# A change to a kernel

A Trainium2 kernel in raw Bass. Each change is traced through the code before it is run; then its result is given, and at the end why.

## The inputs

From the reference program:

~~~python
D_MODEL = 1024
BATCH = 1
SEQ = 256
DEPTH = 2
F32 = jnp.float32
PLE_DIM = 256
EPS = 1e-6
NEG = -1e30
TINY = 1e-30
SSD_W = D_MODEL
SSD_HEAD_DIM = 64
SSD_H = SSD_W // SSD_HEAD_DIM
SSD_G = 2
SSD_HG = SSD_H // SSD_G
SSD_N = 128
SSD_CONV = 5
SSD_XBC = SSD_W + 2 * SSD_G * SSD_N
SSD_CHUNK = 64
HG_W = D_MODEL
HG_HEAD_DIM = 128
HG_H = HG_W // HG_HEAD_DIM
HG_CHUNK = 16
ML_W = D_MODEL
ML_HEAD_DIM = 128
ML_H = ML_W // ML_HEAD_DIM
ML_CHUNK = 64
N_BRANCH = 3
D_FF = 2816
FFN_CONV = 3
IN_SIZES = (SSD_W, SSD_XBC, 2 * SSD_H,
            HG_W, 2 * HG_W, HG_W, HG_W,
            ML_W, ML_W, ML_W, 2 * ML_H, 2 * ML_H, ML_W,
            N_BRANCH * D_MODEL)
N_IN = sum(IN_SIZES)
DEPTH_2 = 1
MIX_WIDTH = D_MODEL
ATTN_WIDTH = MIX_WIDTH // 2
POOL_WIDTH = MIX_WIDTH - ATTN_WIDTH
N_DIFF_HEADS = 4
DIFF_HEAD_DIM = ATTN_WIDTH // (2 * N_DIFF_HEADS)
DIFF_VALUE_DIM = 2 * DIFF_HEAD_DIM
ROT_DIM = DIFF_HEAD_DIM // 4
ROPE_THETA = 500000.0
Q_BLOCK = 128
TOP_K_IN_GROUP = 2
def setup_inputs(seed=0):
    out = dict(first_inputs(seed))
    for name, value in second_inputs(seed + 1).items():
        if name != "x":
            out[name + "_2"] = value
    return out
def setup_inputs(seed=0):
    import zlib
    import numpy as np
    out = dict(_drawn_inputs(seed))
    spreads = {}
    factors = {'ssd_d': 6.849,
     'ssd_norm_g': 3.826,
     'hg_lb_raw': 5.278,
     'hg_norm_g': 6.539,
     'ml_i_bias': 8.0,
     'ml_norm_g': 7.413,
     'norm_ffn_g': 2.998,
     'ffn_conv_b': 3.005,
     'norm1_g_2': 8.0,
     'lambda_q1_2': 8.0,
     'lambda_k1_2': 8.0,
     'lambda_q2_2': 3.501,
     'lambda_k2_2': 8.0,
     'subln_g_2': 8.0,
     'pool_scale_2': 4.29,
     'norm2_g_2': 6.824,
     'b_router_group_2': 8.0,
     'b_router_expert_2': 8.0,
     'final_g_2': 2.957}
    for name, (base, spread) in spreads.items():
        noise = np.random.default_rng([zlib.crc32(name.encode()), seed]).standard_normal(out[name].shape)
        drawn = base * np.exp(spread * noise) if base else spread * noise
        out[name] = jnp.asarray(drawn.astype(out[name].dtype))
    for name, factor in factors.items():
        out[name] = (out[name] * factor).astype(out[name].dtype)
    return out
~~~

## The kernel

This version passes the check below. Parts that the changes do not touch are left out, as marked.

~~~python
from contextlib import ExitStack
import numpy as np
import concourse.bass as bass
from concourse import mybir
F32 = mybir.dt.float32
U32 = mybir.dt.uint32
F32R = mybir.dt.float32r
I32 = mybir.dt.int32
ONE_BITS = 0x3F800000
ALU = mybir.AluOpType
ACT = mybir.ActivationFunctionType
AX_X = mybir.AxisListType.X
P = 128
D = 1024
S = 256
KC = D // P
T = S // P
DEPTH = 2
EPS = 1e-6
NEG = -1e30
TINY = 1e-30
LN_FLOOR = 2.0 ** -60
SSD_H, HG_H, ML_H = 16, 8, 8
SSD_CONV, FFN_CONV = 5, 3
FF = 2816
HG_DELAY = 1
FC = FF // P
UC = 2 * P
UNIT = KC * UC
RING = 4
ERING = 12
E_EARLY = 5
GBANKS = 3
KINDS = (["rows"] + ["z"] * 4 + ["xbc"] * 6 + ["hf"] * 8 + ["hq"] * 4 + ["hi"] * 4 + ["hg"] * 4
# ... lines 35 to 37 left out
OF = {k: KINDS.index(k) for k in dict.fromkeys(KINDS)}
PAIRS1 = 3
ADA1 = len(KINDS)
KINDS = KINDS + ["ada"] * (2 * PAIRS1)
UNITS = len(KINDS)
# ... lines 43 to 55 left out
ORDER = unit_order()
POS = {n: at for at, n in enumerate(ORDER)}
def bank_uses():
    use, out = 0, {}
# ... lines 60 to 75 left out
USE, USES = bank_uses()
EARLY = [n for n, kind in enumerate(KINDS) if kind in ("z", "xbc", "hf", "hq", "hi", "hg")]
MID = [n for n, kind in enumerate(KINDS) if kind in ("gh", "gm", "bh", "bm", "out")][2:]
SPLIT = EARLY + MID + [n for n, kind in enumerate(KINDS) if kind in ("up", "down", "pleg")]
SPLITS = len(SPLIT)
NTH_SPLIT = {n: i for i, n in enumerate(SPLIT)}
assert UNITS % RING == 0 and USES % GBANKS == 0
USES_PER_BANK = USES // GBANKS
PAR = {}
# ... lines 85 to 90 left out
NPAR = _at
CON = {}
# ... lines 93 to 97 left out
NCON = _at
HEADS2, HD2 = 4, 64
GROUPS, PER_GROUP = 4, 8
EXPERTS = GROUPS * PER_GROUP
LAMBDA_INIT = 0.8 - 0.6
ADA_UNITS = 6 * D // UC
PAIRS2 = ADA_UNITS // 2 - DEPTH * PAIRS1
ADA_FIRST = 6
WIN2 = ADA_FIRST
WOUT2 = WIN2 + 8 + 2 * PAIRS2 - ADA_FIRST
ROUTER = WOUT2 + 4
MOE = ROUTER + 1
UNITS2 = MOE + EXPERTS * 6
ALL_UNITS = DEPTH * UNITS + UNITS2
# ... lines 112 to 118 left out
SLOTS = 32
QUARTERS = (0, 32, 64, 96)
# ... lines 121 to 126 left out
WIN_ORDER = (6, 7, 0, 1, 2, 3, 4, 5)
def moe_order():
    out = [(0, j) for j in range(4)]
    for e in range(1, EXPERTS):
        out += [(e, j) for j in range(4)] + [(e - 1, 4), (e - 1, 5)]
    return out + [(EXPERTS - 1, 4), (EXPERTS - 1, 5)]
# ... lines 133 to 160 left out
    def put(name, a):
        c[:, CON[name]:CON[name] + a.shape[1]] = a
# ... lines 163 to 177 left out
    def __init__(self, sem, per_layer, credit=0):
        self.sem, self.per, self.credit = sem, per_layer, credit
    def at(self, lay, n):
        return lay * self.per + (self.credit + n)
class Steps:
    def __init__(self, eng, sem):
        self.eng, self.sem, self.n = eng, sem, 0
    def done(self, ins):
        ins.then_inc(self.sem, 1)
        self.n += 1
    def wait(self, back=0):
        self.eng.wait_ge(self.sem, self.n - back)
def program(nc, stream, par_d, con_d, x_d, par2_d, con2_d, out, upto=None):
    ctx = ExitStack()
    with ctx:
        def sb(name, shape, dt=F32):
            return ctx.enter_context(nc.sbuf_tensor(name, shape, dt))
        def sem(name):
            return ctx.enter_context(nc.semaphore(name))
        with nc.sbuf_tensor("ring", [P, RING, UNIT], F32) as ring, nc.sbuf_tensor("arena", [P, 130, S], F32) as arena:
# ... lines 198 to 206 left out
        with nc.sbuf_tensor("u", [P, KC, S], F32) as u:
# ... lines 208 to 227 left out
        def chunks(at, n):
            return arena[:, at:at + n, :]
        def chunks_r(at, n):
            first = max(a for a in as_r if a <= at)
            return as_r[first][:, at - first:at - first + n, :]
        def flat_r(at, n):
            return chunks_r(at, n).rearrange("p c s -> p (c s)")
        def flat(at, n):
            return arena[:, at:at + n, :].rearrange("p c s -> p (c s)")
        Z, XBC, XTOK, CB = 0, 8, 20, 28
        SE = (32, 35)
        SW = (38, 40, 16, 18)
        SPREAD, MSPREAD = (66, 68, 70, 72), (24, 26, 28, 30)
        HF, HQ, HV, HG, HK, HVT = 42, 58, 66, 74, 82, 98
        HE = (8, 16)
        HATT, HSMALL = 24, 41
        MQ, MK, MO, MERGED = 106, 114, 66, 122
        MVT, ME, MA, HSUM, GH, GM = 32, (51, 54), (82, 85), 98, 88, 8
        HID, FT, PLE, PLG = 8, (98, 100), 42, 50
        WHI, UHI, HIDHI = (58, 66, 74), 82, 102
        WHI1, ULO1 = (106, 114, 122), 90
        WHI2, UHI2, YHHI, YMHI, MGHI = (0, 42, 74), 16, (114, 116, 118, 96), 24, 114
        HLO = 0
        SQ = 106
        Q2, K2, V2, U2, V2T, O2, P2 = 0, 4, 8, 12, 16, 20, 24
        PADA, PADB, EA, WA, WAT, RD = 28, 33, (38, 42), (46, 48), (50, 52), 54
        HIDE, SG2, ROW = (0, 4), 8, 12
        MEMBER, ADA = RD + 3, (60, 62)
        ADA_L = (40, 96, 16)
        UTOK, XE, SGE, HSE, HTE, YE, PK, PKW, WNOW = 0, 8, 12, 14, 16, 18, 20, 21, (22, 23)
        E_AT = {n: 64 + 8 * n for n in range(E_EARLY)} | {n: 24 + 8 * (n - 8) for n in range(8, 11)}
        CON2_AT, PAR2_AT = 114, 121
        banks = [ctx.enter_context(nc.psum_tensor(f"bank{i}", [P, 512], F32)) for i in range(8)]
        G, A = banks[:GBANKS], banks[GBANKS:]
# ... lines 262 to 272 left out
        def high(n):
            return flat_r(high_at(n), KC)
        def high_at(n):
            i = NTH_SPLIT[n]
            if i < len(EARLY):
                return WHI1[i % 3]
            i -= len(EARLY)
            return WHI2[i % 3] if i < len(MID) else WHI[(i - len(MID)) % 3]
        def high_before(n):
            return [m for m in SPLIT if m < n and high_at(m) == high_at(n)][-1:]
        def halves(at, b):
            return chunks(at, 16).rearrange("p (d h) s -> p d (h s)", d=2)[:, :, 4 * b * S:4 * (b + 1) * S]
        def small_f(b):
            return flat((HE[1], MERGED)[b], KC).rearrange("p (d n) -> p d n", d=2)
        def half(x, m, which):
            return x.rearrange("p (n two m) -> p n two m", two=2, m=m)[:, :, which, :]
        def cn(name, a, b):
            return con[:, CON[name] + a:CON[name] + b]
        def pc(name, i=0):
            return par[:, PAR[name] + i:PAR[name] + i + 1]
        def c2(name, a, b):
            at = CON2[name]
            return flat(CON2_AT, 7)[:, at + a:at + b]
        def p2(name, i=0, n=1):
            at = PAR2[name]
            return flat(PAR2_AT, 3)[:, at + i:at + i + n]
        def signal(name, per_layer, credit=0):
            return Signal(sem(name), per_layer, credit)
# ... lines 301 to 333 left out
        SPREADS = (SSD_H + ML_H) // 4
        e_landed += [one.sem for one in (lb_in, lb_exp, nega_exp, sp_abs, sp_ln, rows_ok)]
        E_BASE = [0] * (ERING // 2) + [DEPTH] * (ERING // 2)
# ... lines 337 to 351 left out
        HSTEPS = 18
# ... lines 353 to 403 left out
        gate_ok, hide_ok, y2_fin = sem("expert_gate"), sem("expert_hidden"), sem("x_final")
        utT, utT_cp = sem("u_transposed"), sem("u_by_token_copied")
        r_mem, r_cum, path_ok = sem("route_members"), sem("route_counts"), sem("path_chosen")
        pick_ok, pkw_ok = sem("picks_ready"), sem("weighted_picks_ready")
# ... lines 408 to 412 left out
        def done2(m):
            return unit_done.sem, B2 + m + 1
        def landed2(m):
            return landed[m % RING], 16 * ((B2 + m) // RING + 1)
        def e_slot(m):
            n = m % ERING
            if n in E_AT:
                return flat(E_AT[n], 8)
            return ring[:, (B2 + MOE + (n - E_EARLY if n < 8 else RING - 1)) % RING, :]
        def use2(m):
            if m < WOUT2:
                k = m - WIN2
                return k % GBANKS, UB2 + 1 + k // GBANKS
            return ((2, 5), (0, 4), (1, 5), (2, 6))[m - WOUT2][0], UB2 + ((2, 5), (0, 4), (1, 5), (2, 6))[m - WOUT2][1]
        UB2 = DEPTH * USES_PER_BANK
        PAIR_BANK = ((0, UB2), (1, UB2), (2, UB2), (2, UB2 + 3), (1, UB2 + 4), (2, UB2 + 4))
        def pair2(n):
            return 2 * n if 2 * n < ADA_FIRST else 2 * n + 8
        def q_unit(j):
            return WIN2 + WIN_ORDER.index(j)
        G2 = (UB2 + 5, UB2 + 6, UB2 + 7)
        def evac(lay, unit):
            k = USE[unit]
            s = freed[k % GBANKS]
            return s.sem, s.at(lay, k // GBANKS + 1)
        def last(kind):
            return OF[kind] + KINDS.count(kind) - 1
# ... lines 440 to 549 left out
        SECOND = ("ada", "attn", "dense")
# ... lines 551 to 564 left out
        PAIRS = EXPERTS // 2
        rows_d = nc.dram_tensor("rows_scratch", (SSD_H + ML_H, 2 * S), F32, kind="Internal").ap()
# ... lines 567 to 569 left out
        def _(sp):
# ... lines 571 to 589 left out
            if second:
# ... lines 591 to 594 left out
                with sp.Fori(1, EXPERTS * 6 // ERING) as i:
                    for r in range(ERING):
                        sp.wait_ge(unit_done.sem, i * ERING + (B2 + MOE + r - ERING + 1))
                        sp.dma_start(e_slot(r), stream[i * ERING + (B2 + MOE + r)]).then_inc(e_landed[r], 16)
            if not upto or upto == "dense":
                sp.wait_ge(y2_fin, 2)
                sp.dma_start(out, flat(0, KC)).then_inc(stored, 16)
# ... lines 602 to 632 left out
        def _(pe):
            RHS = {"bs": Z}
            NEED = {"bs": (ys_fin, 1)}
            HILO = {"bm": (YMHI, MO), "out": (MGHI, MERGED)}
            LATE = {OF["bm"]: 4, OF["out"]: 6, OF["pleg"]: 6}
            FIRST = {EARLY[0]: 0, MID[0]: 1, OF["bh"]: 2, OF["bm"]: 3, OF["out"]: 4, OF["up"]: 5, OF["pleg"]: 6}
# ... lines 639 to 752 left out
            def ada_products(w, m, b):
                for k in range(2):
                    for g in range(4):
                        mm = pe.matmul(G[b][32 * g:32 * g + 32, m * UC:(m + 1) * UC],
                                       mod[:, 64 + 2 * g + k:65 + 2 * g + k].broadcast_to([P, 32]), w[:, 2 * g + k, :],
                                       start=(k == 0), stop=(k == 1))
                mm.then_inc(unit_done.sem, 1)
            def ada_columns(n, b, at):
                pe.wait_ge(ada_cp, n + 1)
                for c in range(4):
                    for g in QUARTERS:
                        mm = pe.matmul(G[b][g:g + 32, c:c + 1], flat(at, 2)[:, c * P + g:c * P + g + 32], cn("quarters", 0, 1),
                                       start=True, stop=True)
                mm.then_inc(ada_mm, 1)
            def turn(src, done, lay, wait):
                for q in range(4):
                    for c in range(4):
                        mm = pe.transpose(A[q][:, c * P:(c + 1) * P],
                                          src[:, q % 2 * 4 + c, q // 2 * P:(q // 2 + 1) * P], ident)
                    mm.then_inc(done.sem, 1)
# ... lines 773 to 952 left out
            def norm2(n):
                for c in range(KC):
                    if c % 2 == 0:
                        pe.wait_ge(sq_ready.sem, sq_ready.at(DEPTH, 4 * (n - 1) + c // 2 + 1))
                    mm = pe.matmul(A[4][:, 0:S], ones, arena[:, SQ + c, :], start=(c == 0), stop=(c == KC - 1))
                mm.then_inc(ss_ready.sem, 1)
            def gemm2(m, x):
                b, before = use2(m)
                pe.wait_ge(*landed2(m))
                pe.wait_ge(freed[b].sem, before)
                w = ring[:, m % RING, :].rearrange("p (k m) -> p k m", k=KC)
                for c in range(2):
                    for k in range(KC):
                        if m == WIN2 and c == 0:
                            pe.wait_ge(u_ready.sem, u_ready.at(DEPTH, KC + k + 1))
                        mm = pe.matmul(G[b][:, c * S:(c + 1) * S], w[:, k, c * P:(c + 1) * P], x[:, k, :],
                                       start=(k == 0), stop=(k == KC - 1))
                mm.then_inc(unit_done.sem, 1)
# ... lines 971 to 976 left out
            def ada_pair(n):
                b, before = PAIR_BANK[n]
                pe.wait_ge(freed[b].sem, before)
                for m in range(2):
                    pe.wait_ge(*landed2(pair2(n) + m))
                    ada_products(ring[:, (pair2(n) + m) % RING, :].rearrange("p (k m) -> p k m", k=KC), m, b)
            def ada_cols2(n):
                ada_columns(DEPTH * PAIRS1 + n, PAIR_BANK[n][0], ADA[n % 2])
# ... lines 985 to 991 left out
            ada_pair(2)
            ada_cols2(1)
            norm2(2)
            if upto == "ada":
                return
            for m in range(WIN2, WIN2 + 8):
                gemm2(m, u)
                if m == WIN2:
                    ada_cols2(2)
                if m in (WIN2 + 5, WIN2 + 6):
                    n = m - WIN2 - 5
                    pe.wait_ge(pool_d, 1)
                    if n:
                        pe.wait_ge(pool_fin, 1)
                    for g in (2 * n, 2 * n + 1):
                        mm = pe.matmul(A[4][:, g % 2 * S:g % 2 * S + S], p2("w_pool", g * P, P), arena[:, RD + g, :],
                                       start=True, stop=True)
                    mm.then_inc(pool_mm, 1)
            ada_pair(3)
            for q in range(4):
                b, before = use2(q_unit(q))
                pe.wait_ge(freed[b].sem, before + 1)
                for c in range(2):
                    mm = pe.matmul(A[q][:, c * S:(c + 1) * S], c2("rot", 0, P), arena[:, Q2 + 2 * q + c, :],
                                   start=True, stop=True)
                mm.then_inc(rope_mm, 1)
            for q in range(2):
                b, before = use2(q_unit(4 + q))
                pe.wait_ge(freed[b].sem, before + 1)
            ada_cols2(3)
            pe.wait_ge(rope_ok, 2)
            for i in range(T):
                for c in range(4):
                    mm = pe.transpose(A[i][:, c * P:(c + 1) * P], arena[:, V2 + c, i * P:(i + 1) * P], ident)
                mm.then_inc(v2T, 1)
            ada_pair(4)
            def scores(hd):
                if hd < 2:
                    pe.wait_ge(rope_ok, 4)
                    pe.wait_ge(v2T_cp, 2)
                else:
                    pe.wait_ge(sc_exp, 4 * (hd - 1))
                for i in range(T):
                    for c in range(2):
                        r = slice(64 * c, 64 * c + 64)
                        mm = pe.matmul(A[hd % 2 * 2 + c][:, i * S:(i + 1) * S], arena[r, Q2 + hd, i * P:(i + 1) * P],
                                       arena[r, K2 + hd, :], start=True, stop=True)
                mm.then_inc(sc_ok, 1)
            def values(hd):
                pe.wait_ge(w2_ok, hd + 1)
                if hd:
                    pe.wait_ge(w2T_cp, hd)
                for j in range(T):
                    for i in range(T):
                        mm = pe.transpose(A[4][:, j * S + i * P:j * S + (i + 1) * P],
                                          arena[:, WA[hd % 2] + i, j * P:(j + 1) * P], ident)
                mm.then_inc(w2T, 1)
                pe.wait_ge(w2T_cp, hd + 1)
                for j in range(T):
                    mm = pe.matmul(G[hd // 2][:, hd % 2 * S:hd % 2 * S + S], v2tok[:, j, hd * P:(hd + 1) * P],
                                   arena[:, WAT[hd % 2] + j, :], start=(j == 0), stop=(j == T - 1))
                mm.then_inc(o2_ok, 1)
            scores(0)
            scores(1)
            ada_cols2(4)
            ada_pair(5)
            for hd in range(HEADS2):
                if hd == 0:
                    pe.wait_ge(pool_fin, 2)
                elif hd == 1:
                    ada_cols2(5)
                values(hd)
                if hd + 2 < HEADS2:
                    scores(hd + 2)
            def out_products(m, ks, first, last):
                b, before = use2(m)
                if first:
                    pe.wait_ge(*landed2(m))
                    pe.wait_ge(freed[b].sem, before)
                w = ring[:, m % RING, :].rearrange("p (k m) -> p k m", k=KC)
                for c in range(2):
                    for k in ks:
                        mm = pe.matmul(G[b][:, c * S:(c + 1) * S], w[:, k, c * P:(c + 1) * P], arena[:, O2 + k, :],
                                       start=(first and c == 0 and k == ks[0]), stop=(last and k == ks[-1]), skip_group_check=True)
                if last:
                    mm.then_inc(unit_done.sem, 1)
            pool, heads = range(4, KC), range(4)
            out_products(WOUT2, pool, True, False)
            pe.wait_ge(o2_sq, 1)
            for hd in range(HEADS2):
                mm = pe.matmul(A[hd // 2][:, hd % 2 * S:hd % 2 * S + S], ones, arena[:, SQ + hd, :], start=True, stop=True)
            mm.then_inc(o2_ss, 1)
            for m in (WOUT2 + 1, WOUT2 + 2):
                out_products(m, pool, True, False)
            pe.wait_ge(o2_fin, 1)
            for m in range(WOUT2, WOUT2 + 3):
                out_products(m, heads, False, True)
            gemm2(WOUT2 + 3, chunks(O2, KC))
            norm2(3)
            if upto == "attn":
                return
            pe.wait_ge(*landed2(ROUTER))
            w = ring[:, ROUTER % RING, :].rearrange("p (k m) -> p k m", k=KC)
            for i in range(T):
                o = A[0][:, i * 64:i * 64 + 36]
                for k in range(KC):
                    if i == 0:
                        pe.wait_ge(u_ready.sem, u_ready.at(DEPTH, 2 * KC + k + 1))
                    for g in QUARTERS:
                        pe.matmul(o[g:g + 32], u[:, k, i * P + g:i * P + g + 32], w[:, k, 0:36], start=(k == 0), stop=False,
                                  skip_group_check=True)
                mm = pe.matmul(o, con[0:1, CON["ones"]:CON["ones"] + P], p2("b_route", 0, 36)[0:1], start=False, stop=True,
                               skip_group_check=True)
            mm.then_inc(unit_done.sem, 1)
            for q in range(4):
                for c in range(4):
                    mm = pe.transpose(A[1 + q][:, c * P:(c + 1) * P], u[:, q % 2 * 4 + c, q // 2 * P:(q // 2 + 1) * P], ident)
                mm.then_inc(utT, 1)
            pe.wait_ge(r_mem, 1)
            member = flat(MEMBER, 1)[:, 0:64].rearrange("p (i n) -> p i n", i=T)
            for i in range(T):
                for j in range(T):
                    for g in QUARTERS:
                        pe.matmul(A[0][g:g + 32, 256 + 32 * i:288 + 32 * i], cn("fw", j * S + i * P + g, j * S + i * P + g + 32),
                                  member[:, j], start=(j == 0), stop=(j == T - 1), skip_group_check=True)
            for j in range(T):
                for g in QUARTERS:
                    mm = pe.matmul(A[0][g:g + 32, 320:352], ones[:, g:g + 32], member[:, j], start=(j == 0), stop=(j == T - 1),
                                   skip_group_check=True)
            mm.then_inc(r_cum, 1)
            def spread_row(e):
                pe.wait_ge(wb_free, e + 1)
                pe.wait_ge(r_wT, e + 2)
                pe.matmul(A[4][:, 0:S], ones[0:32, :], arena[0:32, ROW, :], start=True, stop=True).then_inc(wb_mm, 1)
            def dense():
                moe_units((0, 0), 0, None, False)
                pe.wait_ge(r_w, 1)
                pe.wait_ge(utT_cp, 4)
                for i in range(T):
                    mm = pe.transpose(A[1][0:32, i * P:(i + 1) * P], small[:, 128 + 32 * i:160 + 32 * i], ident)
                mm.then_inc(r_T, 1)
                spread_row(0)
                moe_units((0, 4), 1, (0, 0), True)
                spread_row(1)
                with pe.Fori(0, (EXPERTS - 2) // 2) as i:
                    for a in range(2):
                        moe_units((i, 10 + 6 * a), i * 2 + (a + 2), (i * 2 + (a + 1), (a + 1) % 2), False)
                        spread_row(i * 2 + (a + 2))
                moe_units((0, UNITS2 - MOE - 2), None, (EXPERTS - 1, 1), False)
            def pick_tokens(q):
                pe.wait_ge(pick_ok, q + 1)
                if not isinstance(q, int) or q:
                    pe.wait_ge(x_cp, q)
                for c in range(KC):
                    for i in range(T):
                        for g in QUARTERS:
                            mm = pe.matmul(G[1][g:g + 32, c * 2 * SLOTS:(c + 1) * 2 * SLOTS],
                                           utok[:, i, c * P + g:c * P + g + 32], pick2[:, i, :],
                                           start=(i == 0), stop=(i == T - 1), skip_group_check=True)
                mm.then_inc(x_mm, 1)
            def slot_gate_up(i, c):
                r = i * 2
                at = 6 * c - 2 if c or not isinstance(r, int) else 0
                a = c % 2
                pe.wait_ge(x_cp, i + ((c - a) // 2 + 1))
                if c or not isinstance(r, int):
                    pe.wait_ge(hs_ok, r + c)
                for j in range(4):
                    m = at + j
                    pe.wait_ge(e_landed[m % ERING], i * 16 + (16 * (m // ERING + 1) + E_BASE[m % ERING]))
                    w = e_slot(m).rearrange("p (k m) -> p k m", k=2)
                    for k in range(2):
                        for g in QUARTERS:
                            mm = pe.matmul(G[0][g:g + 32, 0:S], xe[:, 2 * j + k, a * SLOTS:(a + 1) * SLOTS],
                                           w[:, k, g * 8:g * 8 + S], start=(j == k == 0), stop=(j == 3 and k == 1),
                                           skip_group_check=True)
                    mm.then_inc(unit_done.sem, 1)
            def slot_turn(i, c):
                r = i * 2
                pe.wait_ge(hs_ok, r + (c + 1))
                pe.wait_ge(pkw_ok, i + (c // 2 + 1))
                if c or not isinstance(r, int):
                    pe.wait_ge(wn_cp, r + c)
                for k in range(T):
                    for g in QUARTERS:
                        pe.matmul(A[4][g:g + 32, S + k * P:S + (k + 1) * P], pickw[:, k, c % 2, :], ident,
                                  start=True, stop=True)
                for n in range(2):
                    for g in QUARTERS:
                        mm = pe.matmul(A[4][g:g + 32, n * 64:(n + 1) * 64], flat(HSE, 1)[0:64, n * P + g:n * P + g + 32],
                                       ident[0:64, 0:64], start=True, stop=True)
                mm.then_inc(ht_mm, 1)
            def slot_down(i, c):
                r = i * 2
                pe.wait_ge(ht_cp, r + (c + 1))
                if c or not isinstance(r, int):
                    pe.wait_ge(ye_cp, r + c)
                for j in range(2):
                    m = (6 * c + 8 if c < EXPERTS - 1 else 6 * c + 4) + j
                    pe.wait_ge(e_landed[m % ERING], i * 16 + (16 * (m // ERING + 1) + E_BASE[m % ERING]))
                    w = e_slot(m).rearrange("p (k m) -> p k m", k=2)
                    for k in range(2):
                        for g in QUARTERS:
                            mm = pe.matmul(G[2][g:g + 32, 0:S], hte[:, k, j, :],
                                           w[:, k, g * 8:g * 8 + S], start=(j == k == 0), stop=(j == 1 and k == 1),
                                           skip_group_check=True)
                    mm.then_inc(unit_done.sem, 1)
            def slot_sum(i, c):
                r = i * 2
                pe.wait_ge(ye_cp, r + (c + 1))
                pe.wait_ge(wn_cp, r + (c + 1))
                start = isinstance(r, int) and c == 0
                for n in range(2):
                    for g in QUARTERS:
                        row = slice(g, g + 32)
                        mm = pe.matmul(A[g // 32][:, n * S:n * S + S], flat(YE, 1)[row, n * P:(n + 1) * P],
                                       arena[row, WNOW[c % 2], :], start=(start and n == 0), stop=False, skip_group_check=True)
                mm.then_inc(s_sum, 1)
            def compact():
                pe.wait_ge(utT_cp, 4)
                pick_tokens(0)
                slot_gate_up(0, 0)
                slot_gate_up(0, 1)
                slot_turn(0, 0)
                pick_tokens(1)
                slot_down(0, 0)
                slot_gate_up(0, 2)
                slot_turn(0, 1)
                slot_sum(0, 0)
                slot_down(0, 1)
                with pe.Fori(0, PAIRS - 2) as i:
                    slot_gate_up(i, 3)
                    pick_tokens(i + 2)
                    slot_turn(i, 2)
                    slot_sum(i, 1)
                    slot_down(i, 2)
                    slot_gate_up(i, 4)
                    slot_turn(i, 3)
                    slot_sum(i, 2)
                    slot_down(i, 3)
                slot_gate_up(0, EXPERTS - 1)
                slot_turn(0, EXPERTS - 2)
                slot_sum(0, EXPERTS - 3)
                slot_down(0, EXPERTS - 2)
                slot_turn(0, EXPERTS - 1)
                slot_sum(0, EXPERTS - 2)
                slot_down(0, EXPERTS - 1)
                slot_sum(0, EXPERTS - 1)
            def moe_units(first, e_gate, e_down, start):
                pair, rest = first
                n = 0
                if e_gate is not None:
                    for j in range(3):
                        pe.wait_ge(freed[j].sem, e_gate + G2[j])
                    if not isinstance(e_gate, int) or e_gate:
                        pe.wait_ge(e4_freed, e_gate)
                for j in range(4) if e_gate is not None else ():
                    at = rest + n
                    pe.wait_ge(e_landed[at % ERING], pair * 16 + (16 * (at // ERING + 1) + E_BASE[at % ERING]))
                    w = e_slot(at).rearrange("p (k m) -> p k m", k=2)
                    for b in range(4):
                        for c in range(2):
                            for k in range(2):
                                mm = pe.matmul(E4[b][:, c * S:(c + 1) * S], w[:, k, c * 512 + b * P:c * 512 + (b + 1) * P],
                                               u[:, 2 * j + k, :], start=(j == c == k == 0), stop=(j == 3 and k == 1),
                                               skip_group_check=True)
                    mm.then_inc(unit_done.sem, 1)
                    n += 1
                if e_down is None:
                    return
                e, par_e = e_down
                pe.wait_ge(hide_ok, (e + 1) * 4)
                for j in range(2):
                    at = rest + n
                    pe.wait_ge(e_landed[at % ERING], pair * 16 + (16 * (at // ERING + 1) + E_BASE[at % ERING]))
                    w = e_slot(at).rearrange("p (k m) -> p k m", k=2)
                    for ch in range(KC):
                        for k in range(2):
                            mm = pe.matmul(A[ch // 2][:, ch % 2 * S:ch % 2 * S + S], w[:, k, ch * P:(ch + 1) * P],
                                           arena[:, HIDE[par_e] + 2 * j + k, :],
                                           start=(start and ch % 2 == 0 and j == k == 0),
                                           stop=False, skip_group_check=True)
                    mm.then_inc(unit_done.sem, 1)
                    n += 1
# ... lines 1276 to 1279 left out
            with pe.Else():
                dense()
            norm2(4)
        @block.scalar
        def _(act):
# ... lines 1285 to 1333 left out
            def prime():
                act.activation(small[:, 255:256], eps[:, 0:1], ACT.Ln)
            def rstd_of(src, log, out, n, ready):
                st.done(act.activation(log, src, ACT.Ln, scale=1.0 / n, bias=eps[:, 0:1]))
                st.wait()
                act.activation(out, log, ACT.Exp, scale=-0.5).then_inc(ready.sem, 1)
            def ada_read(n, b, done, at):
                act.wait_ge(*done)
                act.activation(flat(at, 2), G[b][:, :], ACT.Copy).then_inc(ada_cp, 1)
            def keep_h(lay):
                act.activation(h[:].rearrange("p c s -> p (c s)"), flat(PLG, KC), ACT.Copy)
            def ada_item(k, lay):
                n = ADA1 + 2 * k + 1
                ada_read(lay * PAIRS1 + k, USE[n] % GBANKS, (unit_done.sem, unit_done.at(lay, POS[n] + 1)), ADA_L[k])
# ... lines 1348 to 1520 left out
            def modulate2(n):
                for c in range(KC if n == 2 else 6):
                    act.wait_ge(ur_ready.sem, ur_ready.at(n - 2, c // 2 + 1))
                    scale, shift = ((48, 0), (56, 24))[n - 2]
                    act.activation(u[:, c, :], u[:, c, :], ACT.Identity, scale=mod[:, scale + c:scale + c + 1],
                                   bias=mod[:, shift + c:shift + c + 1]).then_inc(u_ready.sem, 1)
# ... lines 1527 to 1533 left out
            def ada_read2(n):
                if n >= 2:
                    act.wait_ge(ada_mm, DEPTH * PAIRS1 + n - 1)
                ada_read(DEPTH * PAIRS1 + n, PAIR_BANK[n][0], done2(pair2(n) + 1), ADA[n % 2])
# ... lines 1538 to 1553 left out
            def exps(hd):
                act.wait_ge(sc_max, hd + 1)
                for i in range(T):
                    for c in range(2):
                        n = 4 * (hd % 2) + 2 * c + i
                        act.activation(arena[:, EA[hd % 2] + 2 * c + i, :], A[hd % 2 * 2 + c][:, i * S:(i + 1) * S], ACT.Exp,
                                       scale=HD2 ** -0.5, bias=small[:, 8 + n:9 + n],
                                       accum_out=small[:, 16 + n:17 + n]).then_inc(sc_exp, 1)
# ... lines 1562 to 1588 left out
            for q in range(4):
                act.wait_ge(utT, q + 1)
                act.activation(utok[:, q // 2, q % 2 * 512:q % 2 * 512 + 512], A[1 + q][:, :], ACT.Copy)\
                    .then_inc(utT_cp, 1)
            def dense():
                act.wait_ge(*done2(MOE + 3))
                for j in range(4):
                    act.activation(arena[:, SG2 + j, :], E4[j][:, 0:S], ACT.Silu).then_inc(gate_ok, 1)
                with act.Fori(0, EXPERTS - 1) as e:
                    act.wait_ge(unit_done.sem, e * 6 + (B2 + MOE + 8))
                    for j in range(4):
                        act.wait_ge(hide_ok, e * 4 + (j + 1))
                        act.activation(arena[:, SG2 + j, :], E4[j][:, 0:S], ACT.Silu).then_inc(gate_ok, 1)
            def slots_in(q):
                act.wait_ge(x_mm, q + 1)
                act.activation(flat(XE, 2), G[1][:, :], ACT.Copy).then_inc(x_cp, 1)
            def gate(r, c):
                act.wait_ge(unit_done.sem, r * 6 + (B2 + MOE + (6 * c + 2 if c or not isinstance(r, int) else 4)))
                if c or not isinstance(r, int):
                    act.wait_ge(hs_ok, r + c)
                act.activation(arena[0:64, SGE, :], G[0][0:64, 0:S], ACT.Silu).then_inc(sg_ok, 1)
            def outputs(r, c):
                act.wait_ge(unit_done.sem, r * 6 + (B2 + MOE + (6 * c + 10 if c < EXPERTS - 1 else 6 * EXPERTS)))
                if c or not isinstance(r, int):
                    act.wait_ge(ye_cp, r + c)
                act.activation(arena[:, YE, :], G[2][:, 0:S], ACT.Copy).then_inc(ye_cp, 1)
# ... lines 1615 to 1635 left out
            with act.Else():
                dense()
            act.wait_ge(y2_fin, 1)
            norm2(4)
        @block.vector
        def _(dve):
            st = Steps(dve, dve_step)
            V = nc.vector
# ... lines 1644 to 1697 left out
            def decay_args(k, lay, e, spread, col, ready):
                w, row = flat(e, 3), flat(spread, 2)
                for i, d, lo, hi, at, mask in ((0, 0, 0, 256, 0, cn("mf", 0, 256)), (0, 1, 0, 128, 256, cn("mb", 128, 256)),
                                               (1, 0, 128, 256, 384, cn("mf", 0, 128)), (1, 1, 0, 256, 512, cn("mb", 0, 256))):
                    ins = stt(w[:, at:at + hi - lo], row[:, d * S + lo:d * S + hi], ntok[:, i, col(d):col(d) + 1], mask,
                              ALU.add, ALU.min)
                ins.then_inc(ready.sem, 1)
            def clamp(h):
                for c in (h, h + 8):
                    ts(arena[:, HK + c, :], arena[:, HK + c, :], lb[:, 1, c:c + 1], None, ALU.mult)
                    ins = ts(arena[:, HF + c, :], arena[:, HF + c, :], lb[:, 1, c:c + 1], lb[:, 0, c:c + 1],
                             ALU.mult, ALU.add)
                st.done(ins)
            def clamp_tails(b):
                st.wait()
                st.done(ts(small_f(b), halves(HF, b), TINY, LN_FLOOR, ALU.max, ALU.min))
                st.wait()
                ts(halves(HF, b), halves(HF, b), LN_FLOOR, None, ALU.max).then_inc(hclamp.sem, 1)
# ... lines 1716 to 2077 left out
            def ada_keep2(n):
                b, at = PAIR_BANK[n][0], DEPTH * PAIRS1 * 4 + 4 * n
                dve.wait_ge(ada_mm, DEPTH * PAIRS1 + n + 1)
                tt(mod[:, at:at + 4], G[b][:, 0:4], p2("b_ada", at, 4), ALU.add).then_inc(freed[b].sem, 1)
# ... lines 2082 to 2096 left out
            W = S + 16
# ... lines 2098 to 2137 left out
            def maxima(hd):
                dve.wait_ge(sc_ok, hd + 1)
                if hd >= 2:
                    dve.wait_ge(w2_ok, hd - 1)
                n = 4 * (hd % 2)
                for c in range(2):
                    ins = V.tensor_reduce(small[:, 24 + n + 2 * c:26 + n + 2 * c],
                                          A[hd % 2 * 2 + c][:, :].rearrange("p (c s) -> p c s", c=2), AX_X, ALU.max)
                st.done(ins)
                st.wait()
                ts(small[:, 8 + n:12 + n], small[:, 24 + n:28 + n], -(HD2 ** -0.5), None, ALU.mult).then_inc(sc_max, 1)
# ... lines 2149 to 2166 left out
            def turned(hd):
                dve.wait_ge(w2T, hd + 1)
                if hd >= 2:
                    dve.wait_ge(o2_ok, hd - 1)
                V.tensor_copy(flat(WAT[hd % 2], 2), A[4][:, :]).then_inc(w2T_cp, 1)
# ... lines 2172 to 2207 left out
            def view(at, *dims):
                n = int(np.prod(dims))
                v = scr[:, at:at + T * n]
                if len(dims) == 1:
                    return v.rearrange("p (i a) -> p i a", i=T)
                return v.rearrange("p (i a b) -> p i a b", i=T, a=dims[0])
            def op(ins):
                st.done(ins)
                st.wait()
            def first_max(x, n, at):
                mx, t, mn, oh = view(at, 1), view(at + 2, n), view(at + 2 + 2 * n, 1), view(at + 4 + 2 * n, n)
                io = c2("iota", 0, n).rearrange("p (i n) -> p i n", i=1).broadcast_to([P, T, n])
                op(V.tensor_reduce(mx, x, AX_X, ALU.max))
                op(tt(t, x, mx.broadcast_to([P, T, n]), ALU.is_equal))
                op(stt(t, t, -100.0, io, ALU.mult, ALU.add))
                op(V.tensor_reduce(mn, t, AX_X, ALU.min))
                op(ts(mn, mn, 100.0, None, ALU.add))
                op(tt(oh, io, mn.broadcast_to([P, T, n]), ALU.is_equal))
                return mx, oh
# ... lines 2227 to 2245 left out
            def col(at):
                return small[:, at:at + 2].rearrange("p (i n) -> p i n", i=T).broadcast_to([P, T, 8])
# ... lines 2248 to 2273 left out
            op(V.tensor_reduce(small[:, 36:37], A[0][:, 320:352], AX_X, ALU.max))
            ts(path[:, 0:1], small[:, 36:37], SLOTS + 0.5 if upto != "dense" else 0.5, None, ALU.is_gt).then_inc(path_ok, 1)
            members = flat(MEMBER, 1)[:, 0:64].rearrange("p (i n) -> p i n", i=T)
            op(tt(slot, A[0][:, 256:320].rearrange("p (i n) -> p i n", i=T), members, ALU.mult))
            op(ts(slot, slot, -1.0, None, ALU.add))
            def dense():
                dve.wait_ge(r_T, 1)
                V.tensor_copy(rowt[:, :], A[1][0:32, 0:S]).then_inc(r_wT, 1)
                hidden(0, 0)
                hidden(1, 1)
                with dve.Fori(0, (EXPERTS - 2) // 2) as i:
                    for a in range(2):
                        dve.wait_ge(unit_done.sem, (i * 2 + a) * 6 + (B2 + MOE + 10))
                        hidden(i * 2 + (a + 2), a)
                dve.wait_ge(*done2(UNITS2 - 1))
# ... lines 2289 to 2305 left out
            def slot_hidden(r, c):
                dve.wait_ge(sg_ok, r + (c + 1))
                if c or not isinstance(r, int):
                    dve.wait_ge(ht_mm, r + c)
                tt(arena[0:64, HSE, :], arena[0:64, SGE, :], G[0][64:128, 0:S], ALU.mult).then_inc(hs_ok, 1)
            def slot_turned(r, c):
                dve.wait_ge(ht_mm, r + (c + 1))
                V.tensor_copy(flat(HTE, 1)[:, 0:4 * SLOTS], A[4][:, 0:4 * SLOTS]).then_inc(ht_cp, 1)
                if c >= 2 or not isinstance(r, int):
                    dve.wait_ge(s_sum, r + (c - 1))
                V.tensor_copy(arena[:, WNOW[c % 2], :], A[4][:, S:2 * S]).then_inc(wn_cp, 1)
            slots2 = slot.rearrange("p i (q e) -> p i q e", e=2)
            w2 = small[:, 128:192].rearrange("p (i q e) -> p i q e", i=T, e=2)
            ITEMS = [P, T, 2, SLOTS]
            def pair_picks(q):
                iota = c2("iota", 0, SLOTS).rearrange("p (i e s) -> p i e s", i=1, e=1).broadcast_to(ITEMS)
                at = slots2[:, :, q, :].rearrange("p i (e s) -> p i e s", s=1).broadcast_to(ITEMS)
                if not isinstance(q, int) or q:
                    dve.wait_ge(x_mm, q)
                    dve.wait_ge(pkw_ok, q)
                tt(pick, at, iota, ALU.is_equal).then_inc(pick_ok, 1)
            def pair_weights(q):
                w = w2[:, :, q, :].rearrange("p i (e s) -> p i e s", s=1).broadcast_to(ITEMS)
                dve.wait_ge(pick_ok, q + 1)
                if not isinstance(q, int) or q:
                    dve.wait_ge(ht_mm, q * 2)
                tt(pickw, pick, w, ALU.mult).then_inc(pkw_ok, 1)
            def compact():
                pair_picks(0)
                pair_weights(0)
                pair_picks(1)
                slot_hidden(0, 0)
                for e in range(2):
                    slot_turned(0, e)
                    slot_hidden(0, e + 1)
                with dve.Fori(0, PAIRS - 2) as i:
                    pair_weights(i + 1)
                    pair_picks(i + 2)
                    for a in range(2):
                        slot_turned(i * 2, 2 + a)
                        slot_hidden(i * 2, 3 + a)
                pair_weights(PAIRS - 1)
                slot_turned(0, EXPERTS - 2)
                slot_hidden(0, EXPERTS - 1)
                slot_turned(0, EXPERTS - 1)
                dve.wait_ge(s_sum, EXPERTS)
            dve.wait_ge(path_ok, 1)
            some_over = dve.value_load(path[0:1, 0:1].bitcast(I32), min_val=0, max_val=ONE_BITS)
            with dve.If(some_over == 0):
                compact()
            with dve.Else():
                dense()
            for c in range(KC):
                ins = stt(h[:, c, :], A[c // 2][:, c % 2 * S:c % 2 * S + S], mod[:, 40 + c:41 + c], h[:, c, :], ALU.mult, ALU.add)
            ins.then_inc(y2_fin, 1)
            norm2(4, "fin2_g", None)
def units(w):
    n = w.shape[1]
    return w.reshape(KC, P, n // UC, UC).transpose(2, 1, 0, 3).reshape(n // UC, P, UNIT)
def units_by_token(w):
    return w.reshape(2, 4, P, 2, 512).transpose(3, 0, 2, 1, 4).reshape(4, P, UNIT)
def by_channel(v):
    return v.reshape(-1, P).T
def layer_units(i, lay, ada):
    sizes = (("z", D), ("xbc", 1536), ("dt", 32), ("hq", D), ("hf", 2 * D), ("hi", D), ("hg", D), ("mq", D), ("mk", D),
             ("mv", D), ("mi", 16), ("mf", 16), ("mo", D), ("gates", 3 * D))
    seg, at = {}, 0
    for name, n in sizes:
        seg[name] = i["w_in"][lay][:, at:at + n]
        at += n
    rows = np.zeros((D, UC), np.float32)
    rows[:, 0:32], rows[:, 32:48], rows[:, 64:80] = seg["dt"], seg["mi"], seg["mf"]
    g = seg["gates"]
    parts = [units(rows)] + [(units_by_token if k in ("hi", "mv") else units)(seg[k])
                             for k in ("z", "xbc", "hf", "hq", "hi", "hg", "mq", "mk", "mv", "mo")]
    parts.append(np.stack([units(g[:, :D]), units(i["w_br_ssd"][lay])], 1).reshape(8, P, UNIT))
    parts += [units(w) for w in (g[:, D:2 * D], g[:, 2 * D:], i["w_br_hg"][lay], i["w_br_ml"][lay], i["w_out"][lay])]
    parts.append(units(i["w_up"][lay].reshape(D, 2, FC, P).transpose(0, 2, 1, 3).reshape(D, FC * UC)))
    down = np.zeros((3 * D, D), np.float32)
    down[:FF] = i["w_down"][lay]
    parts.append(down.reshape(3, KC, P, 4, UC).transpose(3, 0, 2, 1, 4).reshape(12, P, UNIT))
    parts.append(i["w_ple"][lay].reshape(2, P, D).transpose(1, 0, 2).reshape(1, P, UNIT))
    parts.append(units(i["w_ple_gate"][lay]))
    parts.append(ada[2 * PAIRS1 * lay:2 * PAIRS1 * (lay + 1)])
    return np.concatenate(parts)[ORDER]
def layer_parameters(i, lay):
    par = np.zeros((P, NPAR), np.float32)
    def put(name, a):
        par[:a.shape[0], PAR[name]:PAR[name] + a.shape[1]] = a
    put("mix_g", by_channel(i["norm_mix_g"][lay]))
    put("conv_w", i["ssd_conv_w"][lay].reshape(SSD_CONV, 12, P).transpose(2, 1, 0).reshape(P, 60))
    put("conv_b", by_channel(i["ssd_conv_b"][lay]))
    put("ssd_d", by_channel(np.repeat(i["ssd_d"][lay], 64)))
    put("ssd_g", by_channel(i["ssd_norm_g"][lay]))
    put("hg_g", by_channel(i["hg_norm_g"][lay]))
    put("ml_g", by_channel(i["ml_norm_g"][lay]))
    put("ffn_g", by_channel(i["norm_ffn_g"][lay]))
    put("fconv_w", i["ffn_conv_w"][lay].reshape(FFN_CONV, 2 * FC, P).transpose(2, 1, 0).reshape(P, 132))
    put("fconv_b", by_channel(i["ffn_conv_b"][lay]))
    row_b = np.zeros((P, 1), np.float32)
    row_b[:32, 0] = i["ssd_dt_bias"][lay].ravel()
    row_b[32:48, 0] = i["ml_i_bias"][lay].ravel()
    row_b[64:80, 0] = i["ml_f_bias"][lay].ravel()
    put("row_b", row_b)
    put("a_log", i["ssd_a_log"][lay].reshape(32, 1))
    put("lb_raw", np.concatenate([by_channel(i["hg_lb_raw"][j].ravel()) for j in range(DEPTH)], 1))
    put("lb_mask", np.tile(np.array([[1.0, float(lay >= 1)]], np.float32), (P, 1)))
    put("p", i["p"][lay, 0].T.reshape(2, P, S).transpose(1, 0, 2).reshape(P, 2 * S))
    return par
def second_units(i):
    router = np.zeros((D, UC), np.float32)
    router[:, 0:GROUPS] = i["w_router_group_2"][0]
    router[:, GROUPS:GROUPS + EXPERTS] = i["w_router_expert_2"][0]
    gate_up = np.concatenate([i["w_gate_2"][0], i["w_up_2"][0]], 2)
    gate_up = gate_up.reshape(EXPERTS, 4, 2, P, D).transpose(0, 1, 3, 2, 4).reshape(EXPERTS, 4, P, UNIT)
    down = i["w_down_2"][0].reshape(EXPERTS, 2, 2, P, D).transpose(0, 1, 3, 2, 4).reshape(EXPERTS, 2, P, UNIT)
    experts = np.concatenate([gate_up, down], 1)
    order = moe_order()
    ada = units(i["w_ada_2"][0])[DEPTH * 2 * PAIRS1:]
    return np.concatenate([ada[:ADA_FIRST], units(i["w_in_2"][0])[list(WIN_ORDER)], ada[ADA_FIRST:],
                           units(i["w_out_2"][0]), units(router),
                           experts[[e for e, _ in order], [j for _, j in order]]])
def second_parameters(i):
    par = np.zeros((P, NPAR2), np.float32)
    def put(name, a):
        par[:a.shape[0], PAR2[name]:PAR2[name] + a.shape[1]] = a
    for name, key in (("c", "c_2"), ("b_ada", "b_ada_2"), ("n1_g", "norm1_g_2"), ("n2_g", "norm2_g_2"),
                      ("sub_g", "subln_g_2")):
        put(name, by_channel(i[key][0]))
    put("fin1_g", by_channel(i["final_norm_g"]))
    put("fin2_g", by_channel(i["final_g_2"]))
    put("pool_s", i["pool_scale_2"][0].T)
    put("lam", np.stack([i[f"lambda_{k}_2"][0] for k in ("q1", "k1", "q2", "k2")], 1))
    put("w_pool", i["w_pool_2"][0].transpose(1, 0, 2).reshape(P, 4 * P))
    put("b_route", np.concatenate([i["b_router_group_2"][0], i["b_router_expert_2"][0]])[None])
    return par
def kernel(**inputs):
    import concourse.bacc as _bacc
    from concourse.bass_utils import run_bass_kernel_spmd as _run
    i = {k: np.asarray(v) for k, v in inputs.items()}
    x = i["x"][0].T.reshape(KC, P, S).transpose(1, 0, 2).reshape(P, KC * S)
    arrays = {
        "stream": np.concatenate([layer_units(i, lay, units(i["w_ada_2"][0])) for lay in range(DEPTH)] + [second_units(i)]),
        "par_d": np.stack([layer_parameters(i, lay) for lay in range(DEPTH)]),
        "con_d": constants(),
        "x_d": np.ascontiguousarray(x),
        "par2_d": second_parameters(i),
        "con2_d": constants2(),
    }
    nc = _bacc.Bacc("TRN2", target_bir_lowering=False, num_devices=1)
    args = [nc.dram_tensor(name, a.shape, F32, kind="ExternalInput").ap() for name, a in arrays.items()]
    out = nc.dram_tensor("out", (P, KC * S), F32, kind="ExternalOutput").ap()
    program(nc, *args, out)
    r = _run(nc, [arrays], core_ids=[0])
    return r.results[0]["out"].reshape(P, KC, S).transpose(2, 1, 0).reshape(1, S, D)
~~~

## The check

Each version is built for the chip and then run in the instruction-level simulator with its race detector on. The run must end, and the outputs must be finite and agree with the reference within bounds. A version can fail by a data race, a semaphore race, a deadlock, NaN or inf, wrong values, a read of memory that it has not written, or a refusal by the build. The simulator fills memory that was never written with NaN and refuses most reads of bytes that still belong to an earlier tile.

## Change 1, to the kernel above

~~~diff
--- before.py
+++ after.py
@@ -2455,6 +2455,6 @@
     nc = _bacc.Bacc("TRN2", target_bir_lowering=False, num_devices=1)
     args = [nc.dram_tensor(name, a.shape, F32, kind="ExternalInput").ap() for name, a in arrays.items()]
     out = nc.dram_tensor("out", (P, KC * S), F32, kind="ExternalOutput").ap()
-    program(nc, *args, out)
+    program(nc, *args, out, "dense")
     r = _run(nc, [arrays], core_ids=[0])
     return r.results[0]["out"].reshape(P, KC, S).transpose(2, 1, 0).reshape(1, S, D)
~~~

### Trace

1. The diff has one hunk, one line: `program(nc, *args, out)` gains a positional `"dense"`, which binds to `upto`. No buffer, bank, semaphore or shape is edited. Only tests of `upto` can change.

2. Printed tests of `upto`. PE has `if upto == "ada": return` and `if upto == "attn": return`; neither fires. The store has `if not upto or upto == "dense":`, so `sp.dma_start(out, flat(0, KC))` is still issued after `y2_fin` reaches 2. `SECOND = ("ada", "attn", "dense")` lists the new value, which fits `if second:`; the line that forms `second` is left out. All six arguments before `out` keep their places.

3. The last printed test is `SLOTS + 0.5 if upto != "dense" else 0.5`, so the threshold falls from 32.5 to 0.5. The operand `small[:, 36:37]` is the maximum over `A[0][:, 320:352]`, the 32 member counts. With 256 tokens each picking experts, the maximum is at least 1. `is_gt` gives 1.0, whose bits are `ONE_BITS`, inside the `value_load` range. The Else branch, `dense()`, runs whatever the data. The old kernel holds the same two branches, so no new instruction form is built.

4. Does the unit count hold in dense? PE does units 0..3 with `(0, 0)`, then 4..9 with `(0, 4)`, then 15 trips of 12. Trip 0 covers 10..21, trip 7 covers 94..105, trip 14 covers 178..189. The last call starts at `UNITS2 - MOE - 2` = 190 and takes 190, 191. That is 192 increments, which `done2(UNITS2 - 1)` needs.

5. Landing waits: unit 10 in trip 7 is unit 94 = 12*7 + 10, slot 10; the wait is 7*16 + 16*1 plus base, the eighth load. Unit 190: 190//12 = 15, wait 256 plus base, the sixteenth load. SP's Fori 1..15 loads unit 12i + r after `B2 + MOE + 12i + r - 11`, meaning unit 12i + r - 12 is finished. Refill and consumption match.

6. ACT: first gate waits unit 3. Trip e waits `e*6 + B2 + MOE + 8`: for e=0, units 0..7, expert 1's gates. For e=30 it is 188 units, expert 31's gates. `hide_ok` at e*4 + j + 1 protects SG2 chunk j. No cycle: PE has already finished those gates before waiting for `hide_ok` (e+1)*4.

7. Could `hidden` overwrite a live HIDE buffer? For expert 2i+a+2, DVE waits (2i+a)*6 + 10. At i=0, a=0 that is 10 units, including 8 and 9, the down units of expert 0. At i=14, a=1 it is 184, including the down of expert 29, for expert 31. The parity buffers are safe.

8. HIDE chunks 0..7 overlay UTOK 0..7, written by ACT's copies. PE waits `utT_cp` 4 before incrementing `r_T`; DVE waits `r_T` before `rowt` and `hidden(0, 0)`. In dense nobody reads utok, so the overlay is ordered. ROW is 12, SG2 8..11, early slots 64..103, and slots 8..10 are 24..47: disjoint.

9. PSUM: the transposes for `r_T` write A[1] after `utT_cp` 4, so ACT has emptied it. The first down products have start=True in A[0..3] at ch even, once per bank, and the odd half overwrites because its bits are clear. They follow `hide_ok` 4, which is after DVE's reads of A[0] and A[1]; A[2], A[3] are covered by `utT_cp`. Later experts have start False and accumulate. The Trainium skill says `first_mm` clears the whole bank's bits, so the single start per bank is a form that works.

10. Does `spread_row` collide with readers of A[4]? It waits `wb_free` e+1 and `r_wT` e+2. The `rowt` copy gives one printed increment of `r_wT`; the others, and `wb_free`, `e4_freed` and the `freed` increments, lie in `hidden`, left out. Calls number 0, 1, then 2..31, one per hidden call, so the counting is consistent on the PE side. Its producers cannot be checked.

11. Tail: DVE waits all units before reading A[0..3] into h, then `y2_fin`; ACT waits `y2_fin` 1. Both join `norm2(4)` as after compact.

12. Weighing: the flag forces a complete alternative path with matching printed counts. Dense computes every expert with routing weights rather than compacted picks, so the result should agree. The riskiest access is the A[4] write in `spread_row`, guarded by `pe.wait_ge(wb_free, e + 1)`, whose producer is unseen. The forecast is a pass.

Verdict before the run: it passes the check (chance of passing: 90 in 100).

### Result

The version failed with a data race.

~~~text
PsumBankConflict: PSUM bank conflict (core 0): PE WRITE(bank7) and the earlier Activation READ(bank7) both use PSUM bank 7, partitions 0-31, and nothing orders them: the earlier instruction is Activation instruction #893 and engine PE is only synchronized with Activation instructions through #889.
Prior Instruction I-15541 : ACT Activation wait:S[u_transposed]>=4 out=[dt.float32@arena_set+1536:[[33280, 128], [1, 512]]] in=[dt.float32@bank7_set:[[512, 128], [1, 512]], 0, 1, 0] func=ActivationFunctionType.Copy  update:S[u_by_token_copied]++1
Current Instruction I-13248 :  PE Matmult out=[dt.float32@bank7_set:[[512, 128], [1, 256]]] in=[dt.float32@u_set:[[2048, 128], [1, 256]], dt.float32@arena_set+16768:[[33280, 128], [1, 128]]] start_tensor_calc=True stop_tensor_calc=False tile_size=(128, 128) tile_position=(0, 0) 
~~~

## Trying a fix

Bank 7 is `A[4]`. The earlier read is the ACT copy of `A[1 + q]` at q=3: its output offset 1536 is 1024 + 512 in `utok`, and it gives the fourth `utT_cp`. The PE write reads `u` at offset 0 and weights at 16768 = 64*256 + 3*128, so it is unit 0, b=3, c=0 in `moe_units`; `E4[3]` is therefore bank 7. PE `dense()` calls `moe_units((0, 0), 0, None, False)` before `pe.wait_ge(utT_cp, 4)`, and with `e_gate` 0 the `e4_freed` wait is skipped. The changed `program` line selects this branch. Step 9 ordered only the `r_T` transposes and the down products. A repair can put the full `utT_cp` count before the first gate product; `compact()` already starts so. Moving the existing wait suffices, and it still covers `A[1]`.

~~~diff
--- before.py
+++ after.py
@@ -1125,7 +1125,7 @@
                 pe.matmul(A[4][:, 0:S], ones[0:32, :], arena[0:32, ROW, :], start=True, stop=True).then_inc(wb_mm, 1)
             def dense():
+                pe.wait_ge(utT_cp, 4)
                 moe_units((0, 0), 0, None, False)
                 pe.wait_ge(r_w, 1)
-                pe.wait_ge(utT_cp, 4)
                 for i in range(T):
                     mm = pe.transpose(A[1][0:32, i * P:(i + 1) * P], small[:, 128 + 32 * i:160 + 32 * i], ident)
~~~

The fourth `utT_cp` comes from the very ACT copy named, so every write to `E4[3]` now follows it. The copies' own waits are only for the `utT` increments, which PE gives before the branch; no cycle arises, and no count changes. The remaining risk is a second fault in the dense branch: producers of `wb_free` and `e4_freed` are left out, and later `A[4]` writes rest on them. A pass is likely. Chance of passing: 85 in 100.

The patched version passed the check.

The run confirms that with `pe.wait_ge(utT_cp, 4)` first, the dense branch passes; the patched version was not run on a chip. The patch cures the fault, and the change keeps its whole effect. It gives up the overlap of the expert 0 gate products on the three G banks with ACT's copies. A wait before the first b = 3 product in `moe_units` would keep part of it, but was not tried.

## Why change 1 failed

The deciding rule is in the message, and the Trainium skill's page on PSUM agrees: a TensorE write and a ScalarE read in one bank and quadrant must be ordered, whichever columns they touch. If they overlap in time, the chip raises a collision, and the read mostly returns wrong data.

The wait was already missing from the kernel's `dense()`. Before the change these lines were most likely not taken, because the test inputs seem to have kept to `compact()`. A chip is exposed whenever the two accesses overlap; how often they would was not tested.

The trace in hindsight. Step 9 went wrong by omission. It set the work that follows the wait against `utT_cp`, but not the gate products that `dense()` issued before it. Step 4 counted those units without asking which banks they write. Step 10 did ask about A[4], but only for `spread_row`, and it set `e4_freed` aside as a count hidden in `hidden`. The printed line `if not isinstance(e_gate, int) or e_gate:` shows that the first call does not wait on it at all.

The fourth E4 bank could be inferred before the run. There are eight banks: A[0] to A[3] hold the down sums, three G banks match the three `freed` waits, and `E4[b]` runs over four. That leaves A[4], and `A[1 + q]` at q = 3 reads it.

Step 12 therefore named the wrong A[4] write as the riskiest. The unit, landing and HIDE counts of steps 4 to 7 hold on recount.

To carry over. When a change forces a branch that the tests had not taken, list the first access of each engine to each PSUM bank in that branch and find what orders it after the last access, read or write, that each other engine made to that bank in the same quadrants. Look first at calls whose reuse wait is skipped on the first trip.
